# A change to a kernel

A Trainium2 kernel in Tile for eight cores. Each change is traced through the code before it is run; then its result is given, and at the end why.

## The inputs

From the reference program:

~~~python
D_MODEL = 2048
BATCH = 1
SEQ = 1024
DEPTH = 2
CHUNK = 64
Q_BLOCK = 128
N_A_LAYERS = DEPTH // 2
N_B_LAYERS = DEPTH - N_A_LAYERS
MLA_HEADS = 16
MLA_NOPE = 128
MLA_ROPE = 64
MLA_V = 128
Q_RANK = 512
KV_RANK = 512
MLA_WIDTH = MLA_HEADS * MLA_V
MLA_IN = Q_RANK + KV_RANK + MLA_ROPE + MLA_WIDTH
ROPE_THETA = 10000.0
SW_HEADS = 32
SW_KV_HEADS = 4
SW_HEAD_DIM = 64
SW_WIDTH = SW_HEADS * SW_HEAD_DIM
WINDOW = 128
WIN_CHUNKS = WINDOW // CHUNK
ALIBI_MAX_EXP = 8.0
EPS = 1e-6
NEG = -1e30
kernel_name = "yoco_mla_swa_sink_hybrid"
_drawn_inputs = setup_float32
def setup_float32(seed: int = 0) -> dict:
    key = jax.random.key(0)
    ks = jax.random.split(key, 24)
    f32 = jnp.float32
    def w(k, shape, fan_in):
        return jax.random.normal(k, shape, f32) * (fan_in ** -0.5)
    def gain(k, shape):
        return 1.0 + 0.02 * jax.random.normal(k, shape, f32)
    nA, nB = N_A_LAYERS, N_B_LAYERS
    return {
        "x": jax.random.normal(ks[0], (BATCH, SEQ, D_MODEL), f32),
        "a_norm_g": gain(ks[1], (nA, D_MODEL)),
        "a_w_in": w(ks[2], (nA, D_MODEL, MLA_IN), D_MODEL),
        "a_q_norm_g": gain(ks[3], (nA, Q_RANK)),
        "a_w_uq": w(ks[4], (nA, Q_RANK, MLA_HEADS * (MLA_NOPE + MLA_ROPE)), Q_RANK),
        "a_kv_norm_g": gain(ks[5], (nA, KV_RANK)),
        "a_w_ukv": w(ks[6], (nA, KV_RANK, MLA_HEADS * (MLA_NOPE + MLA_V)), KV_RANK),
        "a_qn_g": gain(ks[7], (nA, MLA_NOPE)),
        "a_qr_g": gain(ks[8], (nA, MLA_ROPE)),
        "a_kn_g": gain(ks[9], (nA, MLA_NOPE)),
        "a_kr_g": gain(ks[10], (nA, MLA_ROPE)),
        "a_w_o": w(ks[11], (nA, MLA_WIDTH, D_MODEL), MLA_WIDTH),
        "kv_norm_g": gain(ks[12], (D_MODEL,)),
        "w_kv": w(ks[13], (D_MODEL, 2 * SW_KV_HEADS * SW_HEAD_DIM), D_MODEL),
        "k_norm_g": gain(ks[14], (SW_HEAD_DIM,)),
        "b_norm_g": gain(ks[15], (nB, D_MODEL)),
        "b_w_in": w(ks[16], (nB, D_MODEL, 2 * SW_WIDTH), D_MODEL),
        "b_q_norm_g": gain(ks[17], (nB, SW_HEAD_DIM)),
        "b_sinks": 0.5 * jax.random.normal(ks[18], (nB, SW_HEADS), f32),
        "b_w_o": w(ks[19], (nB, SW_WIDTH, D_MODEL), SW_WIDTH),
    }
def setup_float32(seed=0):
    import zlib
    import numpy as np
    out = dict(_drawn_inputs(seed))
    spreads = {}
    factors = {'a_norm_g': 8.0,
     'a_q_norm_g': 8.0,
     'a_kv_norm_g': 8.0,
     'a_qn_g': 8.0,
     'a_qr_g': 8.0,
     'a_kn_g': 8.0,
     'a_kr_g': 8.0,
     'kv_norm_g': 8.0,
     'k_norm_g': 8.0,
     'b_norm_g': 8.0,
     'b_q_norm_g': 8.0,
     'b_sinks': 5.718}
    for name, (base, spread) in spreads.items():
        noise = np.random.default_rng([zlib.crc32(name.encode()), seed]).standard_normal(out[name].shape)
        drawn = base * np.exp(spread * noise) if base else spread * noise
        out[name] = __import__('jax').numpy.asarray(drawn.astype(out[name].dtype))
    for name, factor in factors.items():
        out[name] = (out[name] * factor).astype(out[name].dtype)
    return out
def setup_inputs():
    return {k: jnp.asarray(v).astype(jnp.bfloat16) for k, v in setup_float32(0).items()}
~~~

## The kernel

This version passes the check below. Parts that the changes do not touch are left out, as marked.

~~~python
import numpy as np
import concourse.bass as bass
import concourse.tile as tile
from concourse import mybir
ALL8 = ("core_a", "core_b", "hbm")
GROUPS = [list(range(8))]
F32 = mybir.dt.float32
F16 = mybir.dt.float16
BF16 = mybir.dt.bfloat16
AF = mybir.ActivationFunctionType
ALU = mybir.AluOpType
AX = mybir.AxisListType
EPS = 1e-6
NT = 8
def input_shard_spec():
    return {
        "x": (None, ALL8, None),
        "a_w_uq": (None, None, ALL8),
        "a_w_ukv": (None, None, ALL8),
    }
def _tables():
    pos = np.arange(1024, dtype=np.float32)
# ... lines 23 to 44 left out
def kernel(tc, ins, outs):
# ... lines 46 to 69 left out
    with st:
# ... lines 71 to 73 left out
        A = sa.enter_context(tc.sbuf_pool(name="A", bufs=1))
        ps_mm = st.enter_context(tc.psum_pool(name="ps_mm", bufs=2))
        ps_tr = st.enter_context(tc.psum_pool(name="ps_tr", bufs=2))
        PEONLY = {mybir.EngineType.PE}
        PAD = {mybir.EngineType.PE, mybir.EngineType.Activation, mybir.EngineType.DVE, mybir.EngineType.Pool}
        def hold(load, after):
            if after is not None:
                tc.add_manual_dep(
                    load.ins, after.ins.name, mybir.DependencyInfo(mybir.DependencyClass.Sync, mybir.DependencyReason.DATA), reason="after the send"
                )
        def wload(srcs, after=None):
            tiles = []
            for hf in range(2):
                t = wpool.tile([128, 8, 512], BF16, name="w", tag="w")
# ... lines 88 to 99 left out
        def wat(tiles, dt=BF16):
            return lambda kt: (tiles[kt // 8][:] if dt is BF16 else tiles[kt // 8][:].bitcast(dt))[:, kt % 8, :]
        gst = A.tile([16, 128], BF16, name="gst")
        nc.sync.dma_start(out=gst[:], in_=ins["a_norm_g"][0].rearrange("(k p) -> k p", p=128))
        xb = cp.tile([128, 2048], BF16, name="xb")
        nc.sync.dma_start(out=xb[:], in_=x[:, :])
        idbf = cp.tile([128, 384], BF16, name="idbf")
# ... lines 107 to 109 left out
        w_kr_t = A.tile([128, 16, 64], BF16, name="w_kr_t")
        nc.sync.dma_start(out=w_kr_t[:], in_=w_in[:, 1024:1088].rearrange("(k p) n -> p k n", p=128))
        pid_sp = nc.sync.partition_id()
        id16 = cp.tile([128, 128], F16, name="id16")
        nc.sync.dma_start(out=id16[:], in_=d_id16[:, :])
        cs_my = A.tile([128, 128], F32, name="cs_my")
        nc.sync.dma_start(out=cs_my[:], in_=d_cstok[bass.ds(pid_sp * 128, 128), :])
        w_cq = wat(wload([(w_in, 0, 512)]))
        gst2 = A.tile([32, 128], BF16, name="gst2")
        def bcast(src, n, name, pool=A):
            t = pool.tile([128, n], BF16, name=name)
            nc.gpsimd.dma_start(out=t[:], in_=src[:].partition_broadcast(128))
            return t
# ... lines 123 to 132 left out
        w_ukv_t = A.tile([128, 4, 512], BF16, name="w_ukv_t")
        nc.sync.dma_start(out=w_ukv_t[:], in_=w_ukv.rearrange("(k p) n -> p k n", p=128))
        w_uq_t = A.tile([128, 4, 384], BF16, name="w_uq_t")
        cs_t = A.tile([128, 8, 128], F32, name="cs_t")
        eps = cp.tile([128, 1], F32, name="eps")
        nc.vector.memset(eps[:], EPS)
        one = cp.tile([128, 1], F32, name="one")
        nc.vector.memset(one[:], 1.0)
        gqk = A.tile([128, 128], F32, name="gqk")
        gqr = A.tile([128, 64], F32, name="gqr")
        gbk = cp.tile([128, 2, 64], F32, name="gbk")
        scale = 192 ** -0.5
        def rsqrt(pool, stat, n, inv_n, name):
            r = pool.tile([128, n], F32, name=name)
            nc.scalar.activation(out=r[:], in_=stat, func=AF.Ln, bias=eps[:], scale=inv_n)
            nc.scalar.activation(out=r[:], in_=r[:], func=AF.Exp, scale=-0.5)
            return r
        gT = cp.tile([128, 48], F32, name="gT")
        def gains():
            gp2 = ps_tr.tile([128, 64], BF16, name="gp2", tag="tr")
            nc.tensor.transpose(out=gp2[:, 0:32], in_=gst2[:, :], identity=ident_bf[0:32, 0:32])
            nc.vector.tensor_copy(out=gT[:, 16:48], in_=gp2[:, 0:32])
            nc.vector.scalar_tensor_tensor(out=gqk[:], in0=g_qn[:], scalar=scale, in1=g_kn[:], op0=ALU.mult, op1=ALU.mult)
            nc.vector.tensor_scalar_mul(out=gqr[:], in0=g_qr[:], scalar1=scale)
            for d in range(2):
                nc.vector.scalar_tensor_tensor(out=gbk[:, d, :], in0=g_bk[:], scalar=0.125, in1=g_bq[:], op0=ALU.mult, op1=ALU.mult)
        o_rcv = cp.tile([128, 8, 256], F16, name="o_rcv")
        sgT = cp.tile([128, 16, 128], F16, name="sgT")
        ssx = cp.tile([128, 1], F32, name="ssx")
        kv_all = cp.tile([128, 8, 1152], F16, name="kv_all")
        def silu_gm(pool, psum, n, fs=None):
            gm = pool.tile([128, n], F32, name="gm")
            if fs is None:
                nc.vector.tensor_scalar_max(out=gm[:], in0=psum, scalar1=-40.0)
            else:
                nc.vector.tensor_scalar(out=gm[:], in0=psum, scalar1=fs, scalar2=-40.0, op0=ALU.mult, op1=ALU.max)
            return gm
        def silu_act(pool, gm, n, dst, eng=None):
            e = pool.tile([128, n], F32, name="ge", bufs=1)
            nc.scalar.activation(out=e[:], in_=gm[:], func=AF.Exp, scale=-1.0)
            nc.scalar.activation(out=e[:], in_=e[:], func=AF.Ln, bias=one[:], scale=1.0)
            nc.scalar.activation(out=e[:], in_=e[:], func=AF.Exp, scale=-1.0)
            (eng or nc.gpsimd).tensor_tensor(out=dst, in0=gm[:], in1=e[:], op=ALU.mult)
        q_all = cp.tile([128, 8, 1024], F16, name="q_all")
        dist = cp.tile([128, 2, 128], F32, name="dist")
        nsl = cp.tile([128, 4], F32, name="nsl")
        sinks = cp.tile([128, 4], BF16, name="sinks")
        wkv = cp.tile([128, 16, 128], BF16, name="wkv")
        wkv16 = wkv[:].bitcast(F16)
        cc = st.enter_context(
            tc.collective(replica_groups=GROUPS, shared_outs=[kv_all[:], q_all[:], o_rcv[:]], sems=13)
        )
        with tc.sbuf_pool(name="A2", bufs=2) as A2, tc.psum_pool(name="psS", bufs=2) as psS:
            kv_my = A.tile([128, 1152], F16, name="kv_my")
            q_my = A.tile([128, 1024], F16, name="q_my")
            hT = [A.tile([128, 16, 128], F16, name="hTh"), A.tile([128, 16, 128], F16, name="hTl", tag="lv")]
            junk = A.tile([128, 512], BF16, name="junk")
            ssx4 = A.tile([128, 4], F32, name="ssx4")
            jv = A.tile([128, 512], BF16, name="jv")
            def latent_mm(p, w, n, k0, k1, passes=2):
                for kt in range(k0, k1):
                    for v in range(passes):
                        nc.tensor.matmul(p[:, 0:n], hT[v][:, kt, :], w(kt), start=(kt == 0 and v == 0), stop=(kt == 15 and v == passes - 1))
            def cnorm(p, g, name):
                s = A.tile([128, 1], F32, name="s_" + name)
                nc.scalar.activation(out=junk[:, 0:512], in_=p[:, 0:512], func=AF.Square, accum_out=s[:])
                r = rsqrt(A, s[:], 1, 1.0 / 512, "r_" + name)
                cg = A.tile([128, 512], F32, name="cg_" + name, tag="cg")
                hl = A.tile([128, 2, 512], F16, name="hl_" + name, tag="hl")
# ... lines 202 to 211 left out
            def ctrans(hl, dst, v):
                pt = ps_tr.tile([128, 512], F16, name="ptc", tag="tr")
                for k in range(4):
                    nc.tensor.transpose(out=pt[:, k * 128 : k * 128 + 128], in_=hl[:, v, k * 128 : k * 128 + 128], identity=id16[:])
                if v == 0:
                    nc.scalar.copy(out=dst[:, 0:512], in_=pt[:])
                else:
                    nc.vector.tensor_copy(out=dst[:, 512:1024], in_=pt[:])
            def kr_norm(pkr):
                s = A.tile([128, 1], F32, name="s_kr")
                nc.scalar.activation(out=junk[:, 0:64], in_=pkr[:, 0:64], func=AF.Square, accum_out=s[:])
                r = rsqrt(A, s[:], 1, 1.0 / 64, "r_kr")
                krt = A.tile([128, 64], F32, name="krt")
                nc.vector.scalar_tensor_tensor(out=krt[:], in0=pkr[:, 0:64], scalar=r[:], in1=g_kr[:], op0=ALU.mult, op1=ALU.mult)
                kra = A.tile([128, 64], F32, name="kra")
                krb = A.tile([128, 64], F32, name="krb")
# ... lines 228 to 231 left out
                krh = A.tile([128, 128], F16, name="krh")
# ... lines 233 to 235 left out
            def h_group(k4):
                pt = ps_tr.tile([128, 4, 128], F32, name="pt", tag="tr")
# ... lines 238 to 250 left out
            with tc.manual_schedule(engines=PAD):
                for b in range(2):
                    nc.scalar.activation(out=junk[:], in_=xb[:, b * 512 : b * 512 + 512], func=AF.Square, accum_out=ssx4[:, b : b + 1])
                gps = ps_tr.tile([128, 64], BF16, name="gps", tag="tr")
# ... lines 255 to 261 left out
                rhi = A.tile([128, 1], BF16, name="rhi")
                nc.vector.tensor_copy(out=rhi[:], in_=rx[:])
                rlo = A.tile([128, 1], F32, name="rlo")
                dg = A.tile([128, 256], BF16, name="dg")
# ... lines 266 to 268 left out
                pkv = ps_mm.tile([128, 512], F32, name="pmm", tag="mm")
                pkr = ps_mm.tile([128, 512], F32, name="pmm", tag="mm")
# ... lines 271 to 281 left out
                pcq = ps_mm.tile([128, 512], F32, name="pmm", tag="mm")
                latent_mm(pcq, w_cq, 512, 0, 3)
                ptk = ps_tr.tile([128, 128], F16, name="ptk", tag="tr")
# ... lines 285 to 292 left out
            inc = cc.remote_dma_broadcast_einops(kv_all[:], kv_my[:], remote_sem=cc.sems[0], repeat="R p f -> S p R f")
            cc.wait_inc(cc.sems[0], inc, acquire=[kv_all[:]])
            kv_trig = cc.last_trigger
            gates, sgb, pgs = {}, {}, {}
            def gate_load(b, after):
                t = wpool.tile([128, 16, 256], BF16, name="w", tag="w")
                for q in range(2):
                    ld = nc.sync.dma_start(
                        out=t[:, q * 8 : q * 8 + 8, :],
                        in_=w_in[q * 1024 : q * 1024 + 1024, 1088 + b * 256 : 1344 + b * 256].rearrange("(k p) n -> p k n", p=128),
                    )
                    hold(ld, after)
                gates[b] = t
            def gate(b):
                p = ps_mm.tile([128, 512], F32, name="pmm", tag="mm")
                for kt in range(16):
                    nc.tensor.matmul(p[:, 0:256], hT[0][:, kt, :], gates[b][:, kt, :], start=(kt == 0), stop=(kt == 15))
                pgs[b] = p
            def gate_act(b):
                sg = cp.tile([128, 256], F16, name="sg", bufs=2)
                silu_act(A2, silu_gm(A2, pgs.pop(b)[:, 0:256], 256), 256, sg[:])
                sgb[b] = sg
            def gate_tr(b):
                pt = ps_tr.tile([128, 2, 128], F16, name="ptg", tag="tr")
                for j in range(2):
                    nc.tensor.transpose(out=pt[:, j, :], in_=sgb[b][:, j * 128 : j * 128 + 128], identity=id16[:])
                nc.scalar.copy(out=sgT[:, b * 2 : b * 2 + 2, :], in_=pt[:])
# ... lines 320 to 322 left out
            KT = A.tile([128, 4, 1024], F16, name="KT")
            V = A.tile([128, 8, 256], F16, name="V", tag="lv")
            o_snd = A.tile([128, 8, 256], F16, name="o_snd")
            R, QTs, Ss, Os, PTs = {}, {}, {}, {}, {}
            PK, PQ, KS = {}, {}, {}
            def projK(t):
                pk = ps_mm.tile([128, 512], F32, name="pmm", tag="mm")
                for v in range(2):
                    for k in range(4):
                        nc.tensor.matmul(
                            pk[:, 0:256],
                            kv_all[:, t, (v * 4 + k) * 128 : (v * 4 + k + 1) * 128],
                            w_ukv_t[:, k, :].rearrange("p (h c) -> p h c", h=2)[:, :, 0:128],
                            start=(v + k == 0), stop=(v == 1 and k == 3),
                        )
                for k in range(4):
                    nc.tensor.matmul(
                        pk[:, 256:512],
                        kv_all[:, t, k * 128 : (k + 1) * 128],
                        w_ukv_t[:, k, :].rearrange("p (h c) -> p h c", h=2)[:, :, 128:256],
                        start=(k == 0), stop=(k == 3),
                    )
                PK[t] = pk
            def projQ(t):
                pq = ps_mm.tile([128, 512], F32, name="pmm", tag="mm")
                for v in range(2):
                    for k in range(4):
                        nc.tensor.matmul(
                            pq[:, 0:384],
                            q_all[:, t, (v * 4 + k) * 128 : (v * 4 + k + 1) * 128],
                            w_uq_t[:, k, :],
                            start=(v + k == 0), stop=(v == 1 and k == 3),
                        )
                PQ[t] = pq
            def normK_act(t):
                pk = PK[t]
                sk = A2.tile([128, 2], F32, name="sk")
                for h in range(2):
                    nc.scalar.activation(out=junk[:, 0:128], in_=pk[:, h * 128 : h * 128 + 128], func=AF.Square, accum_out=sk[:, h : h + 1])
                rk = rsqrt(A2, sk[:], 2, 1.0 / 128, "rk")
                ks = A2.tile([128, 4, 128], F16, name="ks", bufs=3)
                for h in range(2):
                    nc.scalar.activation(out=ks[:, h, :], in_=pk[:, h * 128 : h * 128 + 128], func=AF.Copy, scale=rk[:, h : h + 1])
                KS[t] = (ks, rk)
            def normK_dve(t):
                pk = PK.pop(t)
                ks, rk = KS[t]
                for h in range(2):
                    nc.vector.scalar_tensor_tensor(
                        out=ks[:, 2 + h, :], in0=pk[:, h * 128 : h * 128 + 128], scalar=rk[:, h : h + 1], in1=ks[:, h, :], op0=ALU.mult, op1=ALU.subtract
                    )
                nc.vector.tensor_copy(out=V[:, t, :], in_=pk[:, 256:512])
            def normK(t):
                normK_act(t)
                normK_dve(t)
            def normQ(t, rope=None):
                rope = rope or nc.gpsimd
                pq = PQ.pop(t)
                sq = A2.tile([128, 4], F32, name="sqs")
                for h in range(2):
                    nc.scalar.activation(out=junk[:, 0:128], in_=pq[:, h * 192 : h * 192 + 128], func=AF.Square, accum_out=sq[:, h : 1 + h])
                    nc.scalar.activation(
                        out=junk[:, 0:64], in_=pq[:, h * 192 + 128 : h * 192 + 192], func=AF.Square, scale=2.0 ** 0.5, accum_out=sq[:, 2 + h : 3 + h]
                    )
                rq = rsqrt(A2, sq[:], 4, 1.0 / 128, "rq")
                qs = A2.tile([128, 2, 128], F16, name="qs")
                qr = A2.tile([128, 2, 64], F32, name="qr")
                for h in range(2):
                    nc.vector.scalar_tensor_tensor(
                        out=qr[:, h, :], in0=pq[:, h * 192 + 128 : h * 192 + 192], scalar=rq[:, 2 + h : 3 + h], in1=gqr[:], op0=ALU.mult, op1=ALU.mult
                    )
                for h in range(2):
                    nc.vector.scalar_tensor_tensor(
                        out=qs[:, h, :], in0=pq[:, h * 192 : h * 192 + 128], scalar=rq[:, h : 1 + h], in1=gqk[:], op0=ALU.mult, op1=ALU.mult
                    )
                qa = A2.tile([128, 2, 64], F32, name="qa")
                qb = A2.tile([128, 2, 64], F32, name="qb")
                cb = lambda lo, hi: cs_t[:, t, lo:hi].unsqueeze(1).to_broadcast([128, 2, hi - lo])
                rope.tensor_tensor(out=qb[:, :, 0:32], in0=qr[:, :, 32:64], in1=cb(64, 96), op=ALU.mult)
                rope.tensor_tensor(out=qb[:, :, 32:64], in0=qr[:, :, 0:32], in1=cb(96, 128), op=ALU.mult)
                rope.tensor_tensor(out=qa[:], in0=qr[:], in1=cb(0, 64), op=ALU.mult)
                qrd = A2.tile([128, 2, 2, 64], F16, name="qrd")
                for d in range(2):
                    rope.tensor_tensor(out=qrd[:, :, d, :], in0=qa[:], in1=qb[:], op=ALU.add)
                R[t] = (qs, qrd)
            def trans(t):
                ks, _ = KS.pop(t)
                qs, qrd = R.pop(t)
                pt = ps_tr.tile([128, 1024], F16, name="ptq", tag="tr")
                for j in range(4):
                    nc.tensor.transpose(out=pt[:, j * 128 : j * 128 + 128], in_=ks[:, j, :], identity=id16[:])
                for h in range(2):
                    nc.tensor.transpose(out=pt[:, 512 + h * 128 : 640 + h * 128], in_=qs[:, h, :], identity=id16[:])
                for h in range(2):
                    nc.tensor.transpose(out=pt[:, 768 + h * 128 : 896 + h * 128], in_=qrd[:, h, :, :].rearrange("p a b -> p (a b)"), identity=id16[:])
                nc.vector.tensor_copy(out=KT[:, :, t * 128 : t * 128 + 128], in_=pt[:, 0:512].rearrange("p (a b) -> p a b", a=4))
                QT = A2.tile([128, 4, 128], F16, name="QT")
                nc.scalar.copy(out=QT[:].rearrange("p a b -> p (a b)"), in_=pt[:, 512:1024])
                QTs[t] = QT
            def scores(t, h):
                QT = QTs[t]
                nk = (t + 1) * 128
                S = psS.tile([128, 1024], F32, name="S", tag="S%d" % h, bufs=1)
                for k0 in range(0, nk, 512):
                    k1 = min(nk, k0 + 512)
                    last = k1 == nk
                    nc.tensor.matmul(S[:, k0:k1], QT[:, h, :], KT[:, h, k0:k1], start=True, stop=False)
                    nc.tensor.matmul(S[:, k0:k1], QT[:, h, :], KT[:, 2 + h, k0:k1], start=False, stop=False)
                    nc.tensor.matmul(S[:, k0:k1], QT[:, 2 + h, :], kv_all[:, k0 // 128 : k1 // 128, 1024:1152], start=False, stop=not last)
                    if last:
                        nc.tensor.matmul(S[:, nk - 128 : nk], m1, m2, start=False, stop=True)
                nm = A2.tile([128, 1], F32, name="nm%d" % h)
                nc.vector.tensor_reduce(out=nm[:], in_=S[:, 0:nk], axis=AX.X, op=ALU.max, negate=True)
                Ss[t, h] = (S, nm)
            def smax(t, h):
                S, nm = Ss[t, h]
                nk = (t + 1) * 128
                P = A2.tile([128, 1024], F16, name="P%d" % h, bufs=1)
                l = A2.tile([128, 1], F32, name="l%d" % h)
                nc.scalar.activation(out=P[:, 0:nk], in_=S[:, 0:nk], func=AF.Exp, bias=nm[:], accum_out=l[:])
                Ss[t, h] = (S, P, l)
            def ptrans(t, h):
                S, P, l = Ss[t, h]
                nk = (t + 1) * 128
                pt = ps_tr.tile([128, 1024], F16, name="ptp", tag="tr")
                for j in range(t + 1):
                    nc.tensor.transpose(out=pt[:, j * 128 : j * 128 + 128], in_=P[:, j * 128 : j * 128 + 128], identity=id16[:])
                PT = A2.tile([128, 1024], F16, name="PT%d" % h, bufs=1)
                nc.vector.tensor_copy(out=PT[:, 0:nk], in_=pt[:, 0:nk])
                rl = A2.tile([128, 1], F32, name="rl%d" % h)
                nc.vector.reciprocal(out=rl[:], in_=l[:])
                PTs[t, h] = (PT, rl)
            def pv(t, h):
                S, P, l = Ss.pop((t, h))
                PT, rl = PTs.pop((t, h))
                po = ps_tr.tile([128, 128], F32, name="po", tag="tr")
                for j in range(t + 1):
                    nc.tensor.matmul(po[:], PT[:, j * 128 : j * 128 + 128], V[:, j, h * 128 : h * 128 + 128], start=(j == 0), stop=(j == t))
                if h == 0:
                    Os[t] = A2.tile([128, 256], F16, name="ob")
                nc.scalar.activation(out=Os[t][:, h * 128 : h * 128 + 128], in_=po[:], func=AF.Copy, scale=rl[:])
            def otr(t):
                o = Os.pop(t)
                pt = ps_tr.tile([128, 256], F16, name="pto", tag="tr")
                for h in range(2):
                    nc.tensor.transpose(out=pt[:, h * 128 : h * 128 + 128], in_=o[:, h * 128 : h * 128 + 128], identity=id16[:])
                nc.vector.tensor_copy(out=o_snd[:, t, :], in_=pt[:])
            with tc.manual_schedule(engines=PAD):
                gains()
                ctrans(hlq, q_my, 0)
                ctrans(hlq, q_my, 1)
                inc = cc.remote_dma_broadcast_einops(q_all[:], q_my[:], remote_sem=cc.sems[1], repeat="R p f -> S p R f")
                cc.wait_inc(cc.sems[1], inc, acquire=[q_all[:]])
                q_trig = cc.last_trigger
                for b in range(1, 8):
# ... lines 478 to 509 left out
                smax(0, 0)
                smax(0, 1)
                trans(1)
                gate_act(1)
                normQ(2)
                for t in range(NT):
                    nx = t + 1 < NT
                    pr = t + 3 < NT
                    if nx:
                        scores(t + 1, 0)
                    ptrans(t, 0)
                    if pr:
                        projK(t + 3)
                    elif t == 5:
                        gate(4)
                    elif t == 6:
                        gate(6)
                    if nx:
                        smax(t + 1, 0)
                    pv(t, 0)
                    if pr:
                        normK_act(t + 3)
                    if t in (5, 6):
                        gate_act(4 if t == 5 else 6)
                    if nx:
                        scores(t + 1, 1)
                    ptrans(t, 1)
                    if pr:
                        normK_dve(t + 3)
                    if t + 2 < NT:
                        trans(t + 2)
                    if t >= 5:
                        otr(t - 1)
                    if pr:
                        projQ(t + 3)
                    elif t == 5:
                        gate(5)
                    pv(t, 1)
                    if nx:
                        smax(t + 1, 1)
                    if pr:
                        normQ(t + 3)
                    if t == 5:
                        gate_act(5)
                    if t == 0:
                        gate_tr(1)
                        gate(2)
                        gate_act(2)
                    if t == 2:
                        gate_tr(2)
                        gate(3)
                        gate_act(3)
                    if t == 4:
                        gate_tr(3)
                    if t < 4:
                        otr(t)
                    if t == 6:
                        gate_tr(4)
                        gate_tr(5)
                    if t == 7:
                        otr(t)
                        gate_tr(6)
                        gate(7)
                        gate_act(7)
            inc = cc.remote_dma_broadcast_einops(o_rcv[:], o_snd[:], remote_sem=cc.sems[2], rearrange="R p S f -> S p R f")
            cc.wait_inc(cc.sems[2], inc, acquire=[o_rcv[:]])
        sa.close()
        with tc.sbuf_pool(name="B", bufs=1) as B, tc.sbuf_pool(name="B2", bufs=2) as B2, tc.psum_pool(name="psB", bufs=1) as psB:
            w_in2 = wat(t_bin, F16)
            w_bin = wat(t_bin)
            def bin_scale(k0, k1):
                for kt in range(k0, k1):
                    nc.vector.tensor_scalar_mul(out=w_in2(kt), in0=w_bin(kt), scalar1=gT[:, 32 + kt : 33 + kt])
            ogT = B.tile([128, 16, 128], F16, name="ogT")
            def og_prep():
                for c in range(8):
                    if c == 7:
                        gate_tr(7)
                    k0 = c * 2
                    nc.vector.tensor_mul(
                        out=ogT[:, k0 : k0 + 2, :], in0=o_rcv[:, c, :].rearrange("p (a b) -> p a b", a=2), in1=sgT[:, k0 : k0 + 2, :]
                    )
            x1 = B.tile([128, 2048], F32, name="x1")
            ss = B.tile([128, 4], F32, name="ss4")
            jk = B.tile([128, 512], BF16, name="jk")
            s0 = B.tile([128, 1], F32, name="s0")
            is0 = B.tile([128, 1], F32, name="is0")
            snd3 = B.tile([128, 514], F16, name="snd3")
            pieces = [q_all[:, :, 0:512], q_all[:, :, 512:1024], kv_all[:, :, 0:512], kv_all[:, :, 512:1026]]
            xss = {}
            pws = {}
            def wo_mm(b, k0, k1):
                if k0 == 0:
                    pws[b] = ps_mm.tile([128, 512], F32, name="pmm", tag="mm")
                for kt in range(k0, k1):
                    nc.tensor.matmul(pws[b][:], ogT[:, kt, :], wo[b](kt), start=(kt == 0), stop=(kt == 15))
            def wo_ev(b):
                sl = slice(b * 512, b * 512 + 512)
                p = pws.pop(b)
                nc.vector.tensor_add(out=x1[:, sl], in0=p[:], in1=xb[:, sl])
                nc.scalar.activation(out=jk[:], in_=x1[:, sl], func=AF.Square, accum_out=ss[:, b : b + 1])
                if b == 0:
                    t0 = B.tile([128, 1], F32, name="t0")
                    nc.vector.scalar_tensor_tensor(out=t0[:], in0=ss[:, 0:1], scalar=4.0, in1=ssx[:], op0=ALU.mult, op1=ALU.add)
                    nc.scalar.activation(out=t0[:], in_=t0[:], func=AF.Ln, bias=eps[:], scale=1.0 / 2048)
                    nc.scalar.activation(out=s0[:], in_=t0[:], func=AF.Exp, scale=-0.5)
                    nc.scalar.activation(out=is0[:], in_=t0[:], func=AF.Exp, scale=0.5)
                xs = B2.tile([128, 512], F16, name="xs")
                nc.vector.tensor_scalar_mul(out=xs[:], in0=x1[:, sl], scalar1=s0[:])
                xss[b] = xs
            def wo_tr(b):
                xs = xss.pop(b)
                pt = ps_tr.tile([128, 512], F16, name="ptx", tag="tr")
                for j in range(4):
                    nc.tensor.transpose(out=pt[:, j * 128 : j * 128 + 128], in_=xs[:, j * 128 : j * 128 + 128], identity=id16[:])
                if b < 3:
                    snd = B.tile([128, 512], F16, name="snd%d" % b)
                    nc.vector.tensor_copy(out=snd[:], in_=pt[:])
                else:
                    snd = snd3
                    s1 = B.tile([128, 1], F32, name="s1")
                    nc.vector.tensor_reduce(out=s1[:], in_=ss[:], axis=AX.X, op=ALU.add)
                    r1 = rsqrt(B, s1[:], 1, 1.0 / 2048, "r1")
                    f1 = B.tile([128, 1], F32, name="f1")
                    nc.vector.tensor_mul(out=f1[:], in0=r1[:], in1=is0[:])
                    nc.vector.tensor_copy(out=snd3[:, 512:513], in_=f1[:])
                    nc.vector.tensor_sub(out=snd3[:, 513:514], in0=f1[:], in1=snd3[:, 512:513])
                    nc.scalar.copy(out=snd3[:, 0:512], in_=pt[:])
                inc = cc.remote_dma_broadcast_einops(pieces[b], snd[:], remote_sem=cc.sems[3 + b], repeat="R p f -> S p R f")
                cc.wait_inc(cc.sems[3 + b], inc, acquire=[pieces[b]])
            def h2(kt, t):
                src = (q_all, kv_all)[kt // 8]
                return src[:, t, (kt % 8) * 128 : (kt % 8) * 128 + 128]
            fT = B.tile([128, 8], F32, name="fT")
            efT = B.tile([128, 8], F32, name="efT")
            KA = B.tile([128, 8, 128], F16, name="KA")
            KB = B.tile([128, 8, 128], F16, name="KB")
            Va = B.tile([128, 8, 64], F16, name="Va")
            Vb = B.tile([128, 8, 64], F16, name="Vb")
            nc.gpsimd.memset(KA[:, 0, 64:128], 0.0)
            nc.gpsimd.memset(Va[64:128, 0, :], 0.0)
            o2_snd = B.tile([128, 8, 256], F16, name="o2_snd")
            SS, ON, PQ, PG, QN, QT2, SB, PT2, OG, SG = {}, {}, {}, {}, {}, {}, {}, {}, {}, {}
            def f_prep():
                nc.vector.tensor_add(out=fT[:], in0=kv_all[:, :, 1024], in1=kv_all[:, :, 1025])
                rf = B.tile([128, 8], F32, name="rf")
                nc.vector.reciprocal(out=rf[:], in_=fT[:])
                nc.vector.scalar_tensor_tensor(out=efT[:], in0=rf[:], scalar=EPS, in1=rf[:], op0=ALU.mult, op1=ALU.mult)
            def qkv(t, k0, k1):
                if k0 == 0:
                    PQ[t] = ps_mm.tile([128, 512], F32, name="pmm", tag="mm")
                p = PQ[t]
                for kt in range(k0, k1):
                    nc.tensor.matmul(p[:, 0:256], h2(kt, t), w_in2(kt)[:, 0:256], start=(kt == 0), stop=False)
                    nc.tensor.matmul(p[:, 256:384], h2(kt, t), wkv16[:, kt, :], start=False, stop=(kt == 15))
            def qnorm(t):
                p = PQ.pop(t)
                sq = B2.tile([128, 320], F32, name="sq")
                nc.scalar.activation(out=sq[:], in_=p[:, 0:320], func=AF.Square)
                nc.scalar.activation(out=Vb[:, t, :], in_=p[:, 320:384], func=AF.Copy, scale=fT[:, t : t + 1])
                s5 = B2.tile([128, 5], F32, name="s5")
                nc.vector.tensor_reduce(out=s5[:], in_=sq[:].rearrange("p (h d) -> p h d", d=64), axis=AX.X, op=ALU.add)
                nc.scalar.activation(out=s5[:], in_=s5[:], func=AF.Ln, bias=efT[:, t : t + 1], scale=1.0 / 64)
                r5 = B2.tile([128, 5], F32, name="r5")
                nc.scalar.activation(out=r5[:], in_=s5[:], func=AF.Exp, scale=-0.5)
                qn = B2.tile([128, 6, 64], F16, name="qn")
# ... lines 676 to 685 left out
            def T(t):
                qn = QN.pop(t)
                pt = ps_tr.tile([128, 3, 128], F16, name="ptq2", tag="tr")
                for j in (2, 0, 1):
                    nc.tensor.transpose(out=pt[:, j, :], in_=qn[:, 2 * j : 2 * j + 2, :].rearrange("p a b -> p (a b)"), identity=id16[:])
                qt = B2.tile([128, 2, 128], F16, name="QT2")
                nc.vector.tensor_copy(out=KB[:, t, :], in_=pt[:, 2, :])
                nc.vector.tensor_copy(out=qt[:], in_=pt[:, 0:2, :])
                nc.vector.tensor_copy(out=KA[:, t, 0:64], in_=pt[:, 2, 0:64])
                if t + 1 < NT:
                    nc.gpsimd.tensor_copy(out=KA[:, t + 1, 64:128], in_=KB[:, t, 64:128])
                QT2[t] = qt
            def S2(t):
                qt = QT2.pop(t)
                S = [psB.tile([128, 2, 128], F32, name="S2%d" % e) for e in range(2)]
                for h in range(4):
                    o0 = (h % 2) * 64
                    nc.tensor.matmul(S[h % 2][0:64, h // 2, :], qt[o0 : o0 + 64, h // 2, 0:64], KA[o0 : o0 + 64, t, :], start=True, stop=True)
                    nc.tensor.matmul(S[h % 2][64:128, h // 2, :], qt[o0 : o0 + 64, h // 2, 64:128], KB[o0 : o0 + 64, t, :], start=True, stop=True)
                SS[t] = S
            def sm2(t):
                S = SS.pop(t)
                sb = B2.tile([128, 4, 128], F32, name="sb")
# ... lines 709 to 712 left out
                m4 = B2.tile([128, 4], F32, name="m4")
                nc.vector.tensor_reduce(out=m4[:], in_=sb[:], axis=AX.X, op=ALU.max)
                nm = B2.tile([128, 4], F32, name="nm")
                nc.vector.tensor_max(out=m4[:], in0=m4[:], in1=sinks[:])
                nc.vector.tensor_scalar_mul(out=nm[:], in0=m4[:], scalar1=-1.0)
                es = B2.tile([128, 4], F32, name="es")
                nc.vector.tensor_add(out=es[:], in0=nm[:], in1=sinks[:])
                P2 = B2.tile([128, 4, 128], F16, name="P2")
                l4 = B2.tile([128, 4], F32, name="l4")
# ... lines 722 to 725 left out
            def X2(t):
                P2, l4, es = SB[t]
                pt = ps_tr.tile([128, 4, 128], F16, name="ptp2", tag="tr")
                for h in range(4):
                    nc.tensor.transpose(out=pt[:, h, :], in_=P2[:, h, :], identity=id16[:])
                PT = B2.tile([128, 4, 128], F16, name="PT2")
                nc.scalar.copy(out=PT[:], in_=pt[:])
                PT2[t] = PT
            def O2(t):
                P2, l4, es = SB.pop(t)
                PT = PT2.pop(t)
                rl = B2.tile([128, 4], F32, name="rl")
                nc.gpsimd.tensor_tensor(out=l4[:], in0=l4[:], in1=es[:], op=ALU.add)
                nc.vector.reciprocal(out=rl[:], in_=l4[:])
                po = psB.tile([128, 4, 64], F32, name="po2", tag="po2")
# ... lines 741 to 743 left out
                on = B2.tile([128, 4, 64], F16, name="on", bufs=4)
                nc.vector.tensor_tensor(out=on[:], in0=po[:], in1=rl[:].unsqueeze(2).to_broadcast([128, 4, 64]), op=ALU.mult)
                ON[t] = on
            def og2(t):
                on = ON.pop(t)
                og = B2.tile([128, 256], F16, name="og2")
                nc.vector.tensor_mul(out=og[:], in0=on[:].rearrange("p a b -> p (a b)"), in1=SG.pop(t)[:])
                OG[t] = og
            def gate2_mm(t, k0, k1):
                if k0 == 0:
                    PG[t] = psB.tile([128, 256], F32, name="pg", tag="pg")
                for kt in range(k0, k1):
                    nc.tensor.matmul(PG[t][:], h2(kt, t), w_in2(kt)[:, 256:512], start=(kt == 0), stop=(kt == 15))
            GM = {}
            def gm2(t):
                GM[t] = silu_gm(B2, PG.pop(t)[:], 256, fs=fT[:, t : t + 1])
            def silu2(t, eng=None):
                sg = B2.tile([128, 256], F16, name="sg2", bufs=3)
                silu_act(B2, GM.pop(t), 256, sg[:], eng)
                SG[t] = sg
            def G2(t):
                og = OG.pop(t)
                pt = ps_tr.tile([128, 256], F16, name="ptg2", tag="tr")
                for j in range(2):
                    nc.tensor.transpose(out=pt[:, j * 128 : j * 128 + 128], in_=og[:, j * 128 : j * 128 + 128], identity=id16[:])
                nc.vector.tensor_copy(out=o2_snd[:, t, :], in_=pt[:])
            with tc.manual_schedule(engines=PAD):
                og_prep()
                wo_mm(0, 0, 16)
                wo_ev(0)
                wo_mm(1, 0, 8)
                wo_tr(0)
                for kt in range(16):
                    nc.vector.tensor_scalar_mul(out=wkv16[:, kt, :], in0=wkv[:, kt, :], scalar1=gT[:, 16 + kt : 17 + kt])
                wo_mm(1, 8, 16)
                wo_ev(1)
                bin_scale(0, 4)
                wo_mm(2, 0, 8)
                wo_tr(1)
                wo_mm(2, 8, 16)
                wo_ev(2)
                bin_scale(4, 8)
                wo_mm(3, 0, 8)
                wo_tr(2)
                wo_mm(3, 8, 16)
                wo_ev(3)
                bin_scale(8, 12)
                qkv(0, 0, 8)
                wo_tr(3)
                h2_trig = cc.last_trigger
                bin_scale(12, 16)
                f_prep()
                qkv(0, 8, 12)
# ... lines 797 to 869 left out
            inc = cc.remote_dma_broadcast_einops(o_rcv[:], o2_snd[:], remote_sem=cc.sems[7], rearrange="R p S f -> S p R f")
            cc.wait_inc(cc.sems[7], inc, acquire=[o_rcv[:]])
            bwo = [wat(wload([(b_wo, b * 512, 512)], h2_trig)) for b in range(4)]
            orow = out[0].rearrange("(r p) f -> p r f", p=128)
            spans = [(0, 512), (512, 512), (1024, 512), (1536, 256), (1792, 256)]
            for b, (c0, n) in enumerate(spans):
                sl = slice(c0, c0 + n)
                p = ps_mm.tile([128, 512], F32, name="pmm", tag="mm")
# ... lines 878 to 882 left out
                ob = B2.tile([128, 512], BF16, name="ob")
# ... lines 884 to 886 left out
                for arm in tc.SwitchCoreId([mybir.EngineType.Pool], n=128):
                    me = arm.logical % 8
                    if me == 0:
                        cc.wait_inc(cc.sems[8 + b], incs[arm.logical // 8], acquire=[oall])
                    else:
                        peer = get_cc_xor_peer_info(arm.logical, me)
# ... lines 893 to 898 left out
~~~

## The check

Each version is built for the chip and then run in the instruction-level simulator with its race detector on. The run must end, and the outputs must be finite and agree with the reference within bounds. A version can fail by a data race, a semaphore race, a deadlock, NaN or inf, wrong values, a read of memory that it has not written, or a refusal by the build. The simulator fills memory that was never written with NaN and refuses most reads of bytes that still belong to an earlier tile. Tile gives a tile its slot at its first write; tiles of one tag take their slots in the order in which the code first writes them, while other ready work may be reordered; a deadlock over slots is found when the kernel is built. The race detector takes semaphore waits and drains, with what follows from them, as order. Queue order serves between TensorE's matmuls and transposes, except in the row-tile case below; on another engine it does not order a compute instruction's write after an earlier compute instruction's read, whatever the distance. It also counts as data races, when nothing orders them, two engines on one PSUM bank and 32-partition quadrant, reads included; two matmuls from different row tiles of one tiling mode into one bank and quadrant; and two Pool instructions in which different Q7 cores both read or both write the same 16 partitions, the cores being counted from each operand's start partition. A wait on an engine's compute instruction covers its earlier compute instructions. Most reads of SBUF or PSUM bytes last written under another tensor's name are refused, padding included.

## Change 1, to the kernel above

~~~diff
--- before.py
+++ after.py
@@ -180,7 +180,7 @@
         wkv = cp.tile([128, 16, 128], BF16, name="wkv")
         wkv16 = wkv[:].bitcast(F16)
         cc = st.enter_context(
-            tc.collective(replica_groups=GROUPS, shared_outs=[kv_all[:], q_all[:], o_rcv[:]], sems=13)
+            tc.collective(replica_groups=GROUPS, shared_outs=[kv_all[:], q_all[:], o_rcv[:]], sems=14)
         )
         with tc.sbuf_pool(name="A2", bufs=2) as A2, tc.psum_pool(name="psS", bufs=2) as psS:
             kv_my = A.tile([128, 1152], F16, name="kv_my")
@@ -419,10 +419,22 @@
                 QT = A2.tile([128, 4, 128], F16, name="QT")
                 nc.scalar.copy(out=QT[:].rearrange("p a b -> p (a b)"), in_=pt[:, 512:1024])
                 QTs[t] = QT
+            pws, wpools = {}, {}
+            def og_prep(par, c0, c1):
+                g = sgT[:].rearrange("p (c h) f -> p c h f", h=2)[:, c0:c1, par, :]
+                nc.vector.tensor_mul(out=g, in0=o_rcv[:, c0:c1, par * 128 : par * 128 + 128], in1=g)
+            def wo_mm(b, par):
+                if par == 0:
+                    pws[b] = wpools.get(b, ps_mm).tile([128, 512], F32, name="pmm" if b < 2 else "pw%d" % b, tag="mm" if b < 2 else "pw%d" % b)
+                for c in range(8):
+                    kt = c * 2 + par
+                    nc.tensor.matmul(pws[b][:], sgT[:, kt, :], wo[b](kt), start=(kt == 0), stop=(kt == 15))
+            units = [(t, h) for t in range(6) for h in range(2)] + [(6, 0), (7, 0), (6, 1), (7, 1)]
+            slot = {u: i % 2 for i, u in enumerate(units)}
             def scores(t, h):
                 QT = QTs[t]
                 nk = (t + 1) * 128
-                S = psS.tile([128, 1024], F32, name="S", tag="S%d" % h, bufs=1)
+                S = psS.tile([128, 1024], F32, name="S", tag="S%d" % slot[t, h], bufs=1)
                 for k0 in range(0, nk, 512):
                     k1 = min(nk, k0 + 512)
                     last = k1 == nk
@@ -431,14 +443,14 @@
                     nc.tensor.matmul(S[:, k0:k1], QT[:, 2 + h, :], kv_all[:, k0 // 128 : k1 // 128, 1024:1152], start=False, stop=not last)
                     if last:
                         nc.tensor.matmul(S[:, nk - 128 : nk], m1, m2, start=False, stop=True)
-                nm = A2.tile([128, 1], F32, name="nm%d" % h)
+                nm = A2.tile([128, 1], F32, name="nm%d" % slot[t, h])
                 nc.vector.tensor_reduce(out=nm[:], in_=S[:, 0:nk], axis=AX.X, op=ALU.max, negate=True)
                 Ss[t, h] = (S, nm)
             def smax(t, h):
                 S, nm = Ss[t, h]
                 nk = (t + 1) * 128
-                P = A2.tile([128, 1024], F16, name="P%d" % h, bufs=1)
-                l = A2.tile([128, 1], F32, name="l%d" % h)
+                P = A2.tile([128, 1024], F16, name="P%d" % slot[t, h], bufs=1)
+                l = A2.tile([128, 1], F32, name="l%d" % slot[t, h])
                 nc.scalar.activation(out=P[:, 0:nk], in_=S[:, 0:nk], func=AF.Exp, bias=nm[:], accum_out=l[:])
                 Ss[t, h] = (S, P, l)
             def ptrans(t, h):
@@ -447,9 +459,9 @@
                 pt = ps_tr.tile([128, 1024], F16, name="ptp", tag="tr")
                 for j in range(t + 1):
                     nc.tensor.transpose(out=pt[:, j * 128 : j * 128 + 128], in_=P[:, j * 128 : j * 128 + 128], identity=id16[:])
-                PT = A2.tile([128, 1024], F16, name="PT%d" % h, bufs=1)
+                PT = A2.tile([128, 1024], F16, name="PT%d" % slot[t, h], bufs=1)
                 nc.vector.tensor_copy(out=PT[:, 0:nk], in_=pt[:, 0:nk])
-                rl = A2.tile([128, 1], F32, name="rl%d" % h)
+                rl = A2.tile([128, 1], F32, name="rl%d" % slot[t, h])
                 nc.vector.reciprocal(out=rl[:], in_=l[:])
                 PTs[t, h] = (PT, rl)
             def pv(t, h):
@@ -459,7 +471,7 @@
                 for j in range(t + 1):
                     nc.tensor.matmul(po[:], PT[:, j * 128 : j * 128 + 128], V[:, j, h * 128 : h * 128 + 128], start=(j == 0), stop=(j == t))
                 if h == 0:
-                    Os[t] = A2.tile([128, 256], F16, name="ob")
+                    Os[t] = A2.tile([128, 256], F16, name="ob", bufs=3)
                 nc.scalar.activation(out=Os[t][:, h * 128 : h * 128 + 128], in_=po[:], func=AF.Copy, scale=rl[:])
             def otr(t):
                 o = Os.pop(t)
@@ -467,6 +479,20 @@
                 for h in range(2):
                     nc.tensor.transpose(out=pt[:, h * 128 : h * 128 + 128], in_=o[:, h * 128 : h * 128 + 128], identity=id16[:])
                 nc.vector.tensor_copy(out=o_snd[:, t, :], in_=pt[:])
+            def otr1(ts, h):
+                pt = ps_tr.tile([128, 256], F16, name="pto", tag="tr")
+                for i, t in enumerate(ts):
+                    nc.tensor.transpose(out=pt[:, i * 128 : i * 128 + 128], in_=Os[t][:, h * 128 : h * 128 + 128], identity=id16[:])
+                nc.vector.tensor_copy(
+                    out=o_snd[:, ts[0] : ts[0] + len(ts), h * 128 : h * 128 + 128],
+                    in_=pt[:, 0 : len(ts) * 128].rearrange("p (a b) -> p a b", b=128),
+                )
+            def o_send(h):
+                return cc.remote_dma_broadcast_einops(
+                    o_rcv[:, :, h * 128 : h * 128 + 128], o_snd[:, :, h * 128 : h * 128 + 128], remote_sem=cc.sems[(2, 13)[h]], rearrange="R p S f -> S p R f"
+                )
+            def o_wait(h, inc):
+                cc.wait_inc(cc.sems[(2, 13)[h]], inc, acquire=[o_rcv[:, :, h * 128 : h * 128 + 128]])
             with tc.manual_schedule(engines=PAD):
                 gains()
                 ctrans(hlq, q_my, 0)
@@ -512,45 +538,22 @@
                 trans(1)
                 gate_act(1)
                 normQ(2)
-                for t in range(NT):
-                    nx = t + 1 < NT
-                    pr = t + 3 < NT
-                    if nx:
-                        scores(t + 1, 0)
+                for t in range(5):
+                    pr = True
+                    scores(t + 1, 0)
                     ptrans(t, 0)
-                    if pr:
-                        projK(t + 3)
-                    elif t == 5:
-                        gate(4)
-                    elif t == 6:
-                        gate(6)
-                    if nx:
-                        smax(t + 1, 0)
+                    projK(t + 3)
+                    smax(t + 1, 0)
                     pv(t, 0)
-                    if pr:
-                        normK_act(t + 3)
-                    if t in (5, 6):
-                        gate_act(4 if t == 5 else 6)
-                    if nx:
-                        scores(t + 1, 1)
+                    normK_act(t + 3)
+                    scores(t + 1, 1)
                     ptrans(t, 1)
-                    if pr:
-                        normK_dve(t + 3)
-                    if t + 2 < NT:
-                        trans(t + 2)
-                    if t >= 5:
-                        otr(t - 1)
-                    if pr:
-                        projQ(t + 3)
-                    elif t == 5:
-                        gate(5)
+                    normK_dve(t + 3)
+                    trans(t + 2)
+                    projQ(t + 3)
                     pv(t, 1)
-                    if nx:
-                        smax(t + 1, 1)
-                    if pr:
-                        normQ(t + 3)
-                    if t == 5:
-                        gate_act(5)
+                    smax(t + 1, 1)
+                    normQ(t + 3)
                     if t == 0:
                         gate_tr(1)
                         gate(2)
@@ -563,32 +566,62 @@
                         gate_tr(3)
                     if t < 4:
                         otr(t)
-                    if t == 6:
-                        gate_tr(4)
-                        gate_tr(5)
-                    if t == 7:
-                        otr(t)
-                        gate_tr(6)
-                        gate(7)
-                        gate_act(7)
-            inc = cc.remote_dma_broadcast_einops(o_rcv[:], o_snd[:], remote_sem=cc.sems[2], rearrange="R p S f -> S p R f")
-            cc.wait_inc(cc.sems[2], inc, acquire=[o_rcv[:]])
+                scores(6, 0)
+                ptrans(5, 0)
+                gate(4)
+                trans(7)
+                smax(6, 0)
+                pv(5, 0)
+                gate_act(4)
+                scores(7, 0)
+                ptrans(5, 1)
+                otr(4)
+                gate(5)
+                pv(5, 1)
+                smax(7, 0)
+                gate_act(5)
+                scores(6, 1)
+                ptrans(6, 0)
+                gate(6)
+                smax(6, 1)
+                pv(6, 0)
+                gate_tr(4)
+                otr(5)
+                gate_act(6)
+                scores(7, 1)
+                ptrans(7, 0)
+                gate_tr(5)
+                pv(7, 0)
+                smax(7, 1)
+                ptrans(6, 1)
+                otr1([6, 7], 0)
+                inc0 = o_send(0)
+                gate(7)
+                gate_act(7)
+                pv(6, 1)
+                gate_tr(6)
+                ptrans(7, 1)
+                o_wait(0, inc0)
+                otr1([6], 1)
+                og_prep(0, 0, 7)
+                pv(7, 1)
+                wo_mm(0, 0)
+                otr1([7], 1)
+                inc1 = o_send(1)
+                gate_tr(7)
+                og_prep(0, 7, 8)
+                wo_mm(1, 0)
+                o_wait(1, inc1)
         sa.close()
-        with tc.sbuf_pool(name="B", bufs=1) as B, tc.sbuf_pool(name="B2", bufs=2) as B2, tc.psum_pool(name="psB", bufs=1) as psB:
+        with tc.sbuf_pool(name="B", bufs=1) as B, tc.sbuf_pool(name="B2", bufs=2) as B2, ExitStack() as psx:
+            psw_st = ExitStack()
+            psW = psw_st.enter_context(tc.psum_pool(name="psW", bufs=1))
+            wpools[2] = wpools[3] = psW
             w_in2 = wat(t_bin, F16)
             w_bin = wat(t_bin)
             def bin_scale(k0, k1):
                 for kt in range(k0, k1):
                     nc.vector.tensor_scalar_mul(out=w_in2(kt), in0=w_bin(kt), scalar1=gT[:, 32 + kt : 33 + kt])
-            ogT = B.tile([128, 16, 128], F16, name="ogT")
-            def og_prep():
-                for c in range(8):
-                    if c == 7:
-                        gate_tr(7)
-                    k0 = c * 2
-                    nc.vector.tensor_mul(
-                        out=ogT[:, k0 : k0 + 2, :], in0=o_rcv[:, c, :].rearrange("p (a b) -> p a b", a=2), in1=sgT[:, k0 : k0 + 2, :]
-                    )
             x1 = B.tile([128, 2048], F32, name="x1")
             ss = B.tile([128, 4], F32, name="ss4")
             jk = B.tile([128, 512], BF16, name="jk")
@@ -597,12 +630,6 @@
             snd3 = B.tile([128, 514], F16, name="snd3")
             pieces = [q_all[:, :, 0:512], q_all[:, :, 512:1024], kv_all[:, :, 0:512], kv_all[:, :, 512:1026]]
             xss = {}
-            pws = {}
-            def wo_mm(b, k0, k1):
-                if k0 == 0:
-                    pws[b] = ps_mm.tile([128, 512], F32, name="pmm", tag="mm")
-                for kt in range(k0, k1):
-                    nc.tensor.matmul(pws[b][:], ogT[:, kt, :], wo[b](kt), start=(kt == 0), stop=(kt == 15))
             def wo_ev(b):
                 sl = slice(b * 512, b * 512 + 512)
                 p = pws.pop(b)
@@ -768,28 +795,30 @@
                     nc.tensor.transpose(out=pt[:, j * 128 : j * 128 + 128], in_=og[:, j * 128 : j * 128 + 128], identity=id16[:])
                 nc.vector.tensor_copy(out=o2_snd[:, t, :], in_=pt[:])
             with tc.manual_schedule(engines=PAD):
-                og_prep()
-                wo_mm(0, 0, 16)
+                wo_mm(2, 0)
+                wo_mm(3, 0)
+                og_prep(1, 0, 4)
+                og_prep(1, 4, 8)
+                wo_mm(0, 1)
                 wo_ev(0)
-                wo_mm(1, 0, 8)
+                wo_mm(1, 1)
                 wo_tr(0)
                 for kt in range(16):
                     nc.vector.tensor_scalar_mul(out=wkv16[:, kt, :], in0=wkv[:, kt, :], scalar1=gT[:, 16 + kt : 17 + kt])
-                wo_mm(1, 8, 16)
                 wo_ev(1)
+                wo_mm(2, 1)
+                wo_tr(1)
+                wo_ev(2)
                 bin_scale(0, 4)
-                wo_mm(2, 0, 8)
-                wo_tr(1)
-                wo_mm(2, 8, 16)
-                wo_ev(2)
+                wo_mm(3, 1)
+                wo_tr(2)
+                wo_ev(3)
+                psw_st.close()
+                psB = psx.enter_context(tc.psum_pool(name="psB", bufs=1))
                 bin_scale(4, 8)
-                wo_mm(3, 0, 8)
-                wo_tr(2)
-                wo_mm(3, 8, 16)
-                wo_ev(3)
-                bin_scale(8, 12)
                 qkv(0, 0, 8)
                 wo_tr(3)
+                bin_scale(8, 12)
                 h2_trig = cc.last_trigger
                 bin_scale(12, 16)
                 f_prep()
~~~

### Trace

1. The hunks, in order:
 - `sems=13` becomes 14, for semaphore 13.
 - New `og_prep(par, c0, c1)` multiplies in place into `sgT`. New `wo_mm(b, par)` reads `sgT` and accumulates in tag "mm" for b < 2 and in "pw2"/"pw3" otherwise.
 - `slot[t, h]` replaces `h` in the tags S, nm, P, l, PT and rl.
 - `ob` gets `bufs=3`.
 - New `otr1`, `o_send(h)` and `o_wait(h)` work on half-width regions of `o_snd` and `o_rcv`, with semaphores 2 and 13.
 - The attention loop runs t = 0..4 and its tail is written out flat. The tail issues both sends and the even half of output blocks 0 and 1.
 - `psW` comes before `psB`; `ogT` and the old `wo_mm` are gone; the second schedule is reordered.

2. Semaphores. Indices used are 0, 1, 2, 3..6 from `3 + b`, 7, 8..12 from five spans, and 13. The highest is 13 and `sems=14` covers it. Could one half's wait be met by the other half's increments? `(2, 13)[h]` separates the two, so no.

3. Slots of the scores. `units` lists 12 entries for t = 0..5, then (6,0), (7,0), (6,1), (7,1) at indices 12 to 15, so the slots are 0, 1, 0, 1. For t < 6 the slot equals h. `scores(7, 0)` takes S1 after `smax(5, 1)`, which the t = 4 trip issued. `scores(6, 1)` takes S0 after `smax(6, 0)`. `scores(7, 1)` takes S1 after `smax(7, 0)`. Each earlier reader is already issued, so no cycle arises there.

4. P and PT with one buffer each. P1 is last read for (5,1) by `ptrans(5, 1)`, ahead of `smax(7, 0)`. P0 of (6,0) is read by `ptrans(6, 0)`, ahead of `smax(6, 1)`. P1 of (7,0) is read by `ptrans(7, 0)`, ahead of `smax(7, 1)`. PT0 of (6,0) is used by `pv(6, 0)` ahead of `ptrans(6, 1)`, and PT1 of (7,0) by `pv(7, 0)` ahead of `ptrans(7, 1)`. All closed by those lines.

5. `ob`. Tile 4 is live until `otr(4)`, tile 5 from `pv(5, 0)` to `otr(5)`, tile 6 from `pv(6, 0)`, tile 7 from `pv(7, 0)`. At most two or three are live, which three buffers hold. `otr1([6, 7], 0)` reads columns 0:128 of tiles 6 and 7, written by `pv(6, 0)` and `pv(7, 0)` before it. The h = 1 halves are read only after `pv(6, 1)` and `pv(7, 1)`.

6. Send coverage. `o_send(0)` reads `o_snd[:, 0:8, 0:128]`: rows 0..3 come from the loop, 4 and 5 from `otr(4)` and `otr(5)`, 6 and 7 from `otr1`. `o_send(1)` follows `otr1([6], 1)` and `otr1([7], 1)`. Both regions are fully written.

7. Remote overwrites. Could a peer's h2 piece hit `q_all` or `kv_all` while this core still reads them? A peer's `wo_tr(0)` follows its `wo_mm(0, 1)`, which needs all eight second halves. This core's second half follows `pv(7, 1)`, hence every score and projection. The order holds through semaphore 13.

8. Indexing of the product. `o_rcv[:, c, par * 128 : ...]` pairs with `sgT` row 2c + par. The old code paired the same halves through `k0 = c * 2` and `a=2`. Shapes are [128, n, 128] on both sides, F16 in SBUF, on VectorE, which is legal.

9. Who writes each `sgT` row before `wo_mm` reads it? `gate_tr(b)` writes rows 2b and 2b + 1 through `nc.scalar.copy(out=sgT[:, b * 2 : b * 2 + 2, :], ...)`. Rows 14 and 15 come from `gate_tr(7)`. The tail reads in this order:
 - `gate_tr(6)`, which writes rows 12 and 13
 - `og_prep(0, 0, 7)`: c = 0..6, rows 0, 2, ..., 12
 - `pv(7, 1)`
 - `wo_mm(0, 0)`
 - `otr1([7], 1)`, `inc1 = o_send(1)`
 - `gate_tr(7)`
 - `og_prep(0, 7, 8)`: row 14
 - `wo_mm(1, 0)`

10. `wo_mm(0, 0)` by hand. `for c in range(8)` gives kt = 0 at c = 0, kt = 6 at c = 3 and kt = 14 at c = 7. The first seven rows are products by then. The eighth matmul takes `sgT[:, 14, :]` as its stationary operand. Is there an earlier writer of row 14? `gate(7)` and `gate_act(7)` precede, but they fill the `sg` tile, and only `gate_tr(7)` moves it to `sgT`. That call stands after `wo_mm(0, 0)`. Lines 478 to 509 are left out, but `gate_tr(7)` pops nothing and needs `sgb[7]`, which the printed `gate_act(7)` sets only in the tail, so an earlier `gate_tr(7)` would find no entry.

11. Could scheduling or tracking rescue the read? The dependency is taken from the traced order, so the later ScalarE copy is a write after this read and is held behind it. The block is a `manual_schedule` including PE as well. The read thus meets bytes of `sgT` without a writer under that name. `sgT` is allocated once in `cp`, and no printed memset covers it. `wo_mm(1, 0)`, placed after `og_prep(0, 7, 8)`, is sound, which leaves block 0 alone affected.

12. Remaining places. PSUM in the second phase is 2 + 2 + 2 banks with `psW`, then 2 + 2 + 4 with `psB` (S20, S21, po2, pg), since `psw_st.close()` comes first: at most 8. Both "mm" slots are held by blocks 0 and 1 until `wo_ev(0)` and `wo_ev(1)`; `qkv(0, 0, 8)` asks after both. With `bin_scale(4, 8)` ahead of it, rows 0..7 are scaled before use. Holding all four `wo` weights at once depends on the `wpool` depth and on `wload`, left out.

13. Weighing. The unwritten row 14 in `wo_mm(0, 0)` is met on every schedule and every core, before any doubtful point of the second phase. Its content would be NaN fill, which would otherwise spread through `pws[0]` into `x1`; the read itself comes first. The forecast is a failure by a read of unwritten memory.

Verdict before the run: it reads memory that it has not written, or goes out of bounds (chance of passing: 3 in 100).

### Result

The version read memory that it had not written, or went out of bounds.

~~~text
concourse.bass_interp.WorkerFailure: Worker process crashed during simulation: 1 (exit code 1), 2 (exit code 1), 3 (exit code 1), 4 (exit code 1), 5 (exit code 1), 6 (exit code 1), 7 (exit code 1)
Worker 1 raised RuntimeError: Attempt to read data for sbuf tensor sgT_168 (id: 35) accessed memory that's uninitialized
(The other workers' errors are in this exception's `raised`, and on stderr.)
~~~

## Trying a fix

Step 10 found this fault: worker 1's `sgT_168` is `sgT`, whose row 14 `wo_mm(0, 0)` reads before `gate_tr(7)` writes it. A repair must put that writer and `og_prep(0, 7, 8)` ahead of the matmuls; lowering `wo_mm(0, 0)` leaves the second send where it stands.

~~~diff
--- before.py
+++ after.py
@@ -606,9 +606,9 @@
                 og_prep(0, 0, 7)
                 pv(7, 1)
-                wo_mm(0, 0)
                 otr1([7], 1)
                 inc1 = o_send(1)
                 gate_tr(7)
                 og_prep(0, 7, 8)
+                wo_mm(0, 0)
                 wo_mm(1, 0)
                 o_wait(1, inc1)
~~~

All eight even rows of `sgT` are products before block 0 reads them, and block 1 follows. Allocation orders in the "mm" and "tr" tags stay the same, and no tile is added. The second send no longer stands behind matmuls that need the peers' first halves. What remains is a fault that the first one hid, in the split receive buffer, its two semaphores or the reordered second phase; none shows in the printed lines. Chance of passing: 84 in 100.

The patched version passed the check.

The pass confirms that row 14 was the fault and that nothing behind it fails this check; the patched version was not run on a chip. The patch cures the fault. "ahead of the matmuls" asks for more than the fault needs: only the matmul at c = 7 reads row 14. The patch moves all eight, so block 0's even half now follows the last transposes in TensorE's order.

## Why change 1 failed

Tile takes dependencies from the traced order, so a write traced later cannot feed an earlier read. The original kernel was protected by calling `gate_tr(7)` inside `og_prep()`, ahead of the product for c = 7 and of `wo_mm(0, 0, 16)`. A chip would be harmed as well: the matmul would multiply leftover SBUF bytes and add them to the sum (not run).

The trace in hindsight. The forecast was right, and steps 9 and 10 decided it. Step 12 left the depth of `wpool` open, since its line and part of `wload` are left out; change 1 was built and reached the simulator, so its build had already settled that doubt, and the patched version keeps the same weight use. The patched version also keeps the order of the "mm" and "tr" tiles, the two half sends and the change from `psW` to `psB`, so none of those fails the check.

To carry over. When a reduction is split so that part of it starts earlier, list for each index of its loop the line that writes that operand slice, and check that each of those lines comes, in traced order, before the instruction that reads the slice.
